# A change to a kernel

A Trainium2 kernel in Tile for eight cores. Each change is traced through the code before it is run; then its result is given, and at the end why.

## The inputs

From the reference program:

~~~python
D_MODEL = 2048
BATCH = 1
SEQ = 256
DEPTH = 2
N_EVEN = (DEPTH + 1) // 2
N_ODD = DEPTH // 2
NORM_EPS = 1e-6
NEG_INF = -1e30
FORCE_SCORE = 1e30
TINY = 1e-30
D_A = D_MODEL
A_DK = 128
A_HEADS = D_A // 128
A_DV = D_A // A_HEADS
A_QK = A_HEADS * A_DK
A_CHUNK = 64
D_B = D_MODEL
B_HEADS = 16
B_DH = D_B // B_HEADS
B_KV = 4
B_HPG = B_HEADS // B_KV
B_KVW = B_KV * B_DH
CMP_LEN = 32
CMP_STRIDE = 16
SEL_LEN = 64
SEL_TOPK = 16
WIN = 512
WIN_QB = 128
SEL_QB = 32
D_RNN = 2560
RG_BLOCKS = 10
RG_BS = D_RNN // RG_BLOCKS
CONV_W = 4
RG_C = 8.0
EVEN_SIZES = (A_QK, A_QK, D_A, D_A, D_B, B_KVW, B_KVW, B_KVW, B_KVW, B_KVW, B_KVW, 3 * B_HEADS, D_B)
EVEN_IN = sum(EVEN_SIZES)
EVEN_SPLIT_AT = tuple(int(v) for v in np.cumsum(EVEN_SIZES)[:-1])
EVEN_MIX = D_A + D_B
kernel_name = "hybrid_hgrn2_nsa_rglru_trunk"
_first_inputs = setup_float32
_narrow_inputs = setup_float32
~~~

The reference program's inputs, by name, type and shape, before any split over the cores:

~~~text
x: bfloat16 [1, 256, 2048]
norm_w: bfloat16 [2, 2048]
final_norm_w: bfloat16 [2048]
even_w_in: bfloat16 [1, 2048, 15408]
even_w_out: bfloat16 [1, 4096, 2048]
hgrn_lb_logits: bfloat16 [1, 2048]
hgrn_norm_w: bfloat16 [1, 2048]
cmp_pe_k: bfloat16 [1, 32, 128]
cmp_w1_k: bfloat16 [1, 4096, 128]
cmp_w2_k: bfloat16 [1, 128, 128]
cmp_pe_v: bfloat16 [1, 32, 128]
cmp_w1_v: bfloat16 [1, 4096, 128]
cmp_w2_v: bfloat16 [1, 128, 128]
odd_w_in: bfloat16 [1, 2048, 5120]
odd_w_out: bfloat16 [1, 2560, 2048]
rg_conv_w: bfloat16 [1, 4, 2560]
rg_conv_b: bfloat16 [1, 2560]
rg_w_a: bfloat16 [1, 10, 256, 256]
rg_b_a: bfloat16 [1, 2560]
rg_w_i: bfloat16 [1, 10, 256, 256]
rg_b_i: bfloat16 [1, 2560]
rg_lambda: bfloat16 [1, 2560]
~~~

## The kernel

This version passes the check below. Parts that the changes do not touch are left out, as marked.

~~~python
import contextlib
import ml_dtypes
import numpy as np
import concourse.bass as bass
from concourse import mybir
BF = mybir.dt.bfloat16
F32 = mybir.dt.float32
AF = mybir.ActivationFunctionType
ALU = mybir.AluOpType
AX = mybir.AxisListType
EPS = 1e-6
TINY = 1e-30
NEG = -1e30
SCALE = 128 ** -0.5
NC_ = 8
ALL8 = ("core_a", "core_b", "hbm")
GROUPS = [list(range(8))]
LEVELS = (1, 2, 4, 8, 16)
def input_shard_spec():
    return {
        "even_w_out": (None, None, ALL8),
        "odd_w_out": (None, None, ALL8),
        "cmp_w1_k": (None, ALL8, None),
        "cmp_w1_v": (None, ALL8, None),
        "cmp_pe_k": (None, ALL8, None),
        "cmp_pe_v": (None, ALL8, None),
        "hgrn_norm_w": (None, ALL8),
        "final_norm_w": (ALL8,),
    }
def _bf(a):
    return np.asarray(a, dtype=np.float32).astype(ml_dtypes.bfloat16)
# ... lines 32 to 52 left out
def kernel(tc, ins, outs):
# ... lines 54 to 56 left out
    V, S, G, T = nc.vector, nc.scalar, nc.gpsimd, nc.tensor
# ... lines 58 to 62 left out
    w_in1 = ins["odd_w_in"]
    quad = pid // 4
    lane = pid % 4
    grp = pid // 2
    with contextlib.ExitStack() as es:
        pool = es.enter_context(tc.tile_pool(name="main", bufs=1))
        psum = es.enter_context(tc.tile_pool(name="psum", bufs=8, space=bass.MemoryType.PSUM))
        SLOT = {
            "wi": "g3", "wg": "wf", "wbg": "wq", "wo0a": "wnq", "wo0b": "wf", "wo1": "wkv",
            "gate6": "xs", "w1sb": "gb", "gate2": "gb", "w1xc": "gc", "gate7": "gc", "mt": "xs", "gate5": "wnq", "w1xa": "xs",  "w1g": "g3", "gate1": "g1", "gate3": "g3", "gate4": "wkv",
            "yo0": "wnq", "yo1": "wf", "junka": "kd", "sgm": "sg", "fs": "sbg", "dg0": "KV", "rb0": "rb0",
            "thg0": "dm0", "thg1": "dm1", "thg2": "PT0", "z": "qself", "dg": "kself", "rb1": "K2_16", "m1": "A",
        }
        l1 = ["a0", "a1", "a2", "hh0", "hh1", "hh2", "tg0", "tg1", "tg2", "gg0", "gg1", "gg2", "x1t", "x2", "sq0", "sq1"]
        l0 = ["Q2_1", "K2_1", "Q2_2", "K2_2", "Q2_4", "K2_4", "f", "kd", "qd", "Q2_8", "K2_8", "Q2_16", "sg", "sbg", "KV", "cb"]
        SLOT.update(zip(l1, l0))
        def sb(name, shape, dt=BF):
            return pool.tile(shape, dt, name=name, tag=SLOT.get(name, name))
        def bank(dt=F32):
            return psum.tile([128, 512 if dt == F32 else 1024], dt, name="ps", tag="ps")
# ... lines 83 to 87 left out
        YW = 258
# ... lines 89 to 101 left out
        def gather(dst, src, **pat):
            s = free_sems.pop(0)
            d = dst if isinstance(dst, bass.AP) else dst[:]
            sr = src if isinstance(src, bass.AP) else src[:]
            inc = cc.remote_dma_broadcast_einops(d, sr, remote_sem=s, **(pat or {"repeat": "R p f -> S p R f"}))
            cc.wait_inc(s, inc, acquire=[d])
# ... lines 108 to 113 left out
        def warm(n):
            ps = psum.tile([128, 512], F32, name="ps", tag="ps")
            for i in range(n):
                T.matmul(ps[:, 0:128], onesr[:, 0:128], onesr[:, 0:128], start=True, stop=True)
# ... lines 118 to 125 left out
        def wslice(w, col, n):
            return w[0, :, bass.ds(col, n)].rearrange("(k p) c -> p k c", p=128)
        def load2(dst, src, n=4, pieces=None):
            k = dst.shape[1] // n
            for i in pieces or range(n):
                nc.sync.dma_start(out=dst[:, i * k:(i + 1) * k, 0:src.shape[2]], in_=src[:, i * k:(i + 1) * k, :])
# ... lines 132 to 139 left out
        prma = sb("prma", [16, 128])
        ch_o = (pid + quad) * 256
        ch_s = quad * 1024 + 1024 + pid * 64
        nc.scalar.dma_start(out=cst[:, 0:128], in_=bfc_d[:, 0:128])
        nc.scalar.dma_start(out=prma[0:16, :], in_=ins["norm_w"][0, :].rearrange("(k p) -> k p", p=128))
        nc.scalar.dma_start(out=cst[:, 128:], in_=bfc_d[:, 128:])
        nc.gpsimd.dma_start(out=lam_[:, 0:2], in_=ins["rg_lambda"][0, bass.ds(ch_o, 256)].rearrange("(k p) -> p k", p=128))
        nc.gpsimd.dma_start(out=lam_[0:64, 2:3], in_=ins["rg_lambda"][0, bass.ds(ch_s, 64)].rearrange("(k p) -> p k", p=64))
        ident = cst[:, 0:128]
        tri = cst[:, 128:256]
        m6 = cst[:, 256:448].rearrange("p (l t) -> p l t", l=6)
        blk = cst[:, 448:576].rearrange("p (j t) -> p j t", j=4)
        cneg = cst[:, 576:606].rearrange("p (t n) -> p t n", t=2)
        def load_out(dst, half):
            load2(dst, ins["even_w_out"][0, half * 2048:(half + 1) * 2048, :].rearrange("(k p) c -> p k c", p=128))
        wq = sb("wq", [128, 16, 256])
        wf = sb("wf", [128, 16, 262])
        wnq = sb("wnq", [128, 16, 256])
        load2(wkv, wslice(w_in0, 10240 + pid * 384, 384), pieces=[1, 2, 3])
        al = sb("al", [128, 260])
        nc.sync.dma_start(out=al[:], in_=al_d[bass.ds(pid, 1), :, :].rearrange("o p c -> p (o c)"))
        slope = al[:, 256:260].bitcast(F32)
        load2(wf, wslice(w_in0, 2048 + pid * 256, 256), n=2)
# ... lines 163 to 174 left out
        def prow(r, n, src):
            nc.gpsimd.dma_start(out=prm[r:r + n, :], in_=src)
        def prow_sh(r, n, src):
            nc.gpsimd.dma_start(out=prm[r:r + n, 0:64], in_=src)
        prow(R_PE, 4, ins["cmp_pe_k"][0])
        prow(R_PE + 4, 4, ins["cmp_pe_v"][0])
        prow(R_GAIN, 2, ins["hgrn_norm_w"][0].rearrange("(k p) -> k p", p=128))
        prow(R_NW1, 2, ins["norm_w"][1, bass.ds(pid * 256, 256)].rearrange("(k p) -> k p", p=128))
        for j in range(4):
            prow(R_CW + 2 * j, 2, ins["rg_conv_w"][0, j, bass.ds(ch_o, 256)].rearrange("(k p) -> k p", p=128))
        prow_sh(R_SH, 4, ins["rg_conv_w"][0, :, bass.ds(ch_s, 64)])
        prow(R_CB, 2, ins["rg_conv_b"][0, bass.ds(ch_o, 256)].rearrange("(k p) -> k p", p=128))
        prow_sh(R_SH + 4, 1, ins["rg_conv_b"][0:1, bass.ds(ch_s, 64)])
        for m in LEVELS:
            G.memset(Q2[m][:], 0.0)
# ... lines 190 to 192 left out
        A = sb("A", [128, 4, 128])
# ... lines 194 to 197 left out
        dum = sb("dum", [128, 2], F32)
        S.activation(dum[:, 0:1], onesf[:, 0:1], AF.Sqrt)
        sm = sb("sm", [128, 4, 3], F32)
        V.memset(sm[:], 1.0)
# ... lines 202 to 211 left out
        def acc(ps, c, w, w0, m, rhs, ks, first, last):
            for k in ks:
                T.matmul(ps[0:m, c:c + 256], w[:, k, w0:w0 + m], rhs(k), start=(first and k == ks[0]), stop=(last and k == ks[-1]))
        ALLK = list(range(16))
        h0 = lambda k: hT[:, k, :]
        kps = [bank() for _ in range(3)]
        def kv_part(q4, js=(0, 1, 2)):
            for j in js:
                acc(kps[j], 0, wkv, j * 128, 128, h0, ALLK[q4 * 4:(q4 + 1) * 4], q4 == 0, q4 == 3)
        for hf in range(2):
            if hf == 1:
                kv_part(0)
            for t in range(2):
                S.activation(junka[:], xs[:, t, hf * 1024:(hf + 1) * 1024], AF.Square, scale=2048 ** -0.5, accum_out=ssp[:, t, hf:hf + 1])
                for g in (2 * hf, 2 * hf + 1):
                    ps = bank(BF)
# ... lines 228 to 237 left out
        V.tensor_tensor(ss0[:], ssp[:, :, 0], ssp[:, :, 1], op=ALU.add)
        S.activation(ss0[:], ss0[:], AF.Sqrt, bias=epst[:, 0:1])
        V.reciprocal(r0[:], ss0[:])
        std = sb("std", [128, 2], F32)
# ... lines 242 to 244 left out
        def row_diag(name, r):
            rb = sb(name + "_b", [128, 2])
            rl = sb(name + "_l", [128, 2], F32)
            d = sb(name, [128, 2, 2, 128])
            V.tensor_copy(rb[:], r)
            for t in range(2):
                V.tensor_scalar(d[:, 0, t, :], ident, r[:, t:t + 1], None, op0=ALU.mult)
            V.tensor_tensor(rl[:], r, rb[:], op=ALU.subtract)
            for t in range(2):
                V.tensor_scalar(d[:, 1, t, :], ident, rl[:, t:t + 1], None, op0=ALU.mult)
            return d
        def row_bcast(ps, d):
            for i in range(2):
                T.matmul(ps[:, 0:256], onesr[:, 0:128], d[:, i, :, :].rearrange("p t c -> p (t c)"), start=(i == 0), stop=(i == 1))
# ... lines 259 to 263 left out
        V.scalar_tensor_tensor(lt[:], lam_[:], -1.0, lam_[:], op0=ALU.mult, op1=ALU.max)
        S.activation(lt[:], lt[:], AF.Exp, scale=-1.0)
        S.activation(lt[:], lt[:], AF.Ln, bias=1.0)
        S.activation(dum[:, 0:1], onesf[:, 0:1], AF.Sigmoid)
        def rstd_of(name, ssum, n, inv):
            ms = sb(name + "_ms", [128, n], F32)
            r = sb(name, [128, n], F32)
            G.tensor_scalar(ms[:], ssum, inv, EPS, op0=ALU.mult, op1=ALU.add)
            G.tensor_tensor(r[:], ms[:], mhalf[:, 0:n], op=ALU.pow)
            return r
        def proj_cm(ps, c, w, w0, m, rhs):
            acc(ps, c, w, w0, m, rhs, ALLK, True, True)
        def both(w):
            ps = bank()
            for h in range(2):
                proj_cm(ps, h * 256, w, h * 128, 128, h0)
            return ps
        def two(ap):
            return ap.rearrange("p (h t) -> p h t", h=2)
# ... lines 283 to 301 left out
        for g, n in enumerate(["rg_b_a", "rg_b_i"]):
            nc.gpsimd.dma_start(out=prb[2 * g:2 * g + 2, :], in_=ins[n][0, bass.ds(ch_o, 256)].rearrange("(k p) -> k p", p=128))
            nc.gpsimd.dma_start(out=prb[4 + g:5 + g, 0:64], in_=ins[n][0:1, bass.ds(ch_s, 64)])
        V.tensor_scalar(cng[:], lam_[:], -1.0, 0.0, op0=ALU.mult, op1=ALU.max)
        V.tensor_tensor(lt[:], lt[:], cng[:], op=ALU.add)
# ... lines 307 to 316 left out
        S.activation(fs[:], f[:], AF.Sigmoid)
        S.activation(kd[:], f[:], AF.Sigmoid, scale=-1.0)
        S.activation(dum[:, 0:1], onesf[:, 0:1], AF.Exp)
        wg = sb("wg", [128, 16, 256])
# ... lines 321 to 327 left out
        E = {1: f[:]}
# ... lines 329 to 333 left out
        for m in (32, 64, 128):
            Q2[m] = sb(f"Q2_{m}", [128, 512 // (2 * m), m])
            K2[m] = sb(f"K2_{m}", [128, 512 // (2 * m), m])
        def level(m, x, X2, half):
            nb = 512 // (2 * m)
            v = lambda tl: tl.rearrange("p (b two m) -> p b two m", two=2, m=m)
            xh = v(x[:])[:, :, half, :]
            dst = v(X2[m][:])[:, :, half, :] if m <= 16 else X2[m][:]
            if half == 0:
                G.tensor_copy(dst, xh)
            else:
                S.activation(dst, xh, AF.Copy)
            if m < 128:
                e = E[m].rearrange("p (b two) -> p b two", two=2)
                V.tensor_tensor(xh, xh, e[:, :, 1 - half:2 - half].to_broadcast([128, nb, m]), op=ALU.mult)
        level(1, kd, K2, 0)
        sgm = sb("sgm", [128, 512], F32)
        ps = both(wq)
        V.tensor_tensor(two(qd[:]), two(ps[:, 0:512]), rb0b, op=ALU.mult)
        S.activation(sgm[:], qd[:], AF.Tanh, scale=0.5)
        level(2, kd, K2, 0)
        V.scalar_tensor_tensor(qd[:], sgm[:], 1.0, qd[:], op0=ALU.add, op1=ALU.mult)
# ... lines 356 to 362 left out
        xo = sb("xo", [128, 2, 256])
        nc.sync.dma_start(out=xo[:], in_=ins["x"][0, :, bass.ds(pid * 256, 256)].rearrange("(t p) c -> p t c", p=128))
        level(8, kd, K2, 0)
        qT = sb("qT", [128, 2, 256])
# ... lines 367 to 377 left out
        def i_evac(t):
            S.activation(vh[:, t, :], ips[t][:, 0:256], AF.Copy, scale=r0h[:, t:t + 1])
            S.activation(gt[:, t, :], ips[t][:, 256:262], AF.Tanh, scale=r0h[:, t:t + 1])
        level(1, sgm, Q2, 1)
        level(16, kd, K2, 0)
# ... lines 383 to 387 left out
        KV = sb("KV", [128, 4, 256])
        for i in (1, 3, 0, 2):
            V.tensor_copy(KV[:, i, :], kvflat[:, bass.ds((8 + 4 * i + grp) * 256, 256)])
        pc = sb("pc", [128, 34], F32)
        V.tensor_copy(pc[:], prps[:, 0:34])
# ... lines 393 to 399 left out
        for s in range(2):
            for g in range(4):
                seg = kvflat[:, bass.ds(pid * 4 + (s * 4 + g) * 256, 228)]
                win = seg.rearrange("p (n x) -> p n x", x=4)
                G.tensor_tensor(
# ... lines 405 to 424 left out
        def score_mm(h, t):
            n = (t + 1) * 128
            qs = qT[:, h, t * 128:(t + 1) * 128]
            sps = bank()
            for b in range(2):
                reg = sps[:, b * 256:b * 256 + n]
                T.matmul(reg, qs, KV[:, 2 * b, 0:n], start=True, stop=True)
            score_ps[h, t] = sps
        def score(h, t):
            i = h * 2 + t
            n = (t + 1) * 128
            sps = score_ps[h, t]
            for b in range(2):
                reg = sps[:, b * 256:b * 256 + n]
                V.tensor_tensor_reduce(reg, reg, mt[:, h, t * 128:t * 128 + n], 1.0, -3e38, ALU.add, ALU.max, mx[:, i, b + 1:b + 2])
            V.tensor_scalar(nm[:, i, 1:3], mx[:, i, 1:3], -SCALE, None, op0=ALU.mult)
            pe_ = sb(f"pe{i}", [128, 2, 256])
            for b in range(2):
                S.activation(pe_[:, b, 0:n], sps[:, b * 256:b * 256 + n], AF.Exp, scale=SCALE, bias=nm[:, i, b + 1:b + 2], accum_out=sm[:, i, b + 1:b + 2])
            pex.append(pe_)
        def cmp_mm():
            ps = bank()
            for s in range(2):
                for l in range(4):
                    T.matmul(ps[:, s * 60:(s + 1) * 60], w1[s][:, l, :], cb[:, s, :, l], start=(l == 0), stop=(l == 3))
            return ps
        def cmp_send(ps):
            pm = sb("pm", [128, 8, 30], F32)
            pmv = pm[:].rearrange("p (g b) (s n) -> p g b s n", b=2, s=2)
            for s in range(2):
                S.activation(pmv[:, :, :, s, :], ps[:, s * 60:(s + 1) * 60].rearrange("p (g n) -> p g n", g=4).unsqueeze(2).to_broadcast([128, 4, 2, 15]), AF.Copy, scale=gate5[:, 0:1])
            gather(pall, pm, rearrange="R P S F -> S P R F")
        sg = sb("sg", [128, 2, 256], F32)
        gps_ = []
        def gate_mm(t):
            gps_.append(bank())
            for k in range(16):
                T.matmul(gps_[t][:, 0:256], hT[:, k, t * 128:(t + 1) * 128], wg[:, k, :], start=(k == 0), stop=(k == 15))
        def gate_act(t):
            S.activation(sg[:, t, :], gps_[t][:, 0:256], AF.Tanh, scale=r0h[:, t:t + 1])
        def gate_mul(t):
            V.scalar_tensor_tensor(sg[:, t, :], sg[:, t, :], 1.0, gps_[t][:, 0:256], op0=ALU.add, op1=ALU.mult)
# ... lines 467 to 484 left out
        def att_sum(h):
            dps = att_ps[h][0]
            dm = sb(f"dm{h}", [128, 2, 6, 32])
            V.tensor_tensor(dm[:], dps[:, 0:384].rearrange("p (s l t) -> p s l t", s=2, l=6), m6.unsqueeze(1).to_broadcast([128, 2, 6, 32]), op=ALU.mult)
            V.tensor_tensor(dm[:, :, 0:3, :], dm[:, :, 0:3, :], dm[:, :, 3:6, :], op=ALU.add)
            att_dm[h] = dm
        def att_place(h):
            dm = att_dm[h]
            yield V.tensor_tensor(dm[:, :, 0, :], dm[:, :, 0, :], dm[:, :, 1, :], op=ALU.add)
            for j in range(4):
                r = slice(j * 32, (j + 1) * 32)
                yield V.tensor_tensor(A[r, h * 2:h * 2 + 2, r], dm[r, :, 0, :], dm[r, :, 2, :], op=ALU.add)
        def att_copy(h):
            bps = att_ps[h][1]
            S.copy(A2[:, h, :], bps[:, 0:128])
            for j in range(2):
                S.copy(A[j * 64:j * 64 + 32, h * 2:h * 2 + 2, j * 64 + 32:j * 64 + 64], bps[j * 64:j * 64 + 32, 256:320].rearrange("p (s t) -> p s t", s=2))
            S.copy(A[0:64, h * 2:h * 2 + 2, 64:128], bps[0:64, 128:256].rearrange("p (s t) -> p s t", s=2))
        def weights():
            V.tensor_scalar(gt[:], gt[:], 0.5, 0.5, op0=ALU.mult, op1=ALU.add)
            V.reciprocal(cf[:, :, 1:3], sm[:, :, 1:3])
            c = cf[:, :, 1:3].rearrange("p (h t) b -> p h t b", h=2)
            V.tensor_tensor(c, c, gt[:].rearrange("p t (h c) -> p h t c", h=2)[:, :, :, 1:3], op=ALU.mult)
        def weigh(h, t, pool_side=False):
            n = (t + 1) * 128
            if pool_side:
                p_ = pex[h * 2 + t][:, :, 0:n]
                G.tensor_tensor(p_, p_, cf[:, h * 2 + t, 1:3].unsqueeze(2).to_broadcast([128, 2, n]), op=ALU.mult)
            else:
                for b in range(2):
                    p_ = pex[h * 2 + t][:, b, 0:n]
                    V.tensor_scalar(p_, p_, cf[:, h * 2 + t, b + 1:b + 2], None, op0=ALU.mult)
# ... lines 517 to 520 left out
        def cmp_sum():
            V.tensor_reduce(hid[:].rearrange("p s n -> p (s n)"), pall[:].rearrange("p r n -> p n r"), axis=AX.X, op=ALU.add)
            S.activation(hs[:], hid[:], AF.Tanh, scale=0.5)
        def cmp_hidden():
            V.scalar_tensor_tensor(hb[:], hs[:], 1.0, hid[:], op0=ALU.add, op1=ALU.mult)
        def cmp_out_mm():
            ps = bank()
            T.matmul(ps[:, 0:15], w2[0][:], hb[:, 0, :], start=True, stop=True)
            T.matmul(ps[0:15, 128:256], hb[:, 1, :], w2[1][:], start=True, stop=True)
            return ps
        def cmp_out_evac(ps):
            V.tensor_scalar(kcT[:], ps[:, 0:15], 0.5, None, op0=ALU.mult)
            V.tensor_scalar(vc[0:15, :], ps[0:15, 128:256], 0.5, None, op0=ALU.mult)
# ... lines 534 to 536 left out
        def cmp_score_mm():
            cps = bank()
            for h in range(2):
                for t in range(2):
                    i = h * 2 + t
                    T.matmul(cps[:, i * 16:i * 16 + 15], qT[:, h, t * 128:(t + 1) * 128], kcT[:], start=True, stop=True)
            return cps
        def cmp_softmax(cps, other):
            next(other)
            V.tensor_tensor(csc[:], cps[:, 0:64].rearrange("p (i n) -> p i n", n=16)[:, :, 0:15], ct[:, :, 0:15], op=ALU.add)
            next(other)
            V.tensor_reduce(mx[:, :, 0:1], csc[:], axis=AX.X, op=ALU.max)
            next(other)
            V.tensor_scalar(nm[:, :, 0:1], mx[:, :, 0:1], -SCALE, 1e27, op0=ALU.mult, op1=ALU.min)
            list(other)
            for i in range(4):
                S.activation(pcx[:, i, :], csc[:, i, :], AF.Exp, scale=SCALE, bias=nm[:, i, 0:1], accum_out=sm[:, i, 0:1])
        def cmp_weigh():
            V.tensor_scalar(sm[:, :, 0:1], sm[:, :, 0:1], 1e-20, None, op0=ALU.max)
            yield V.reciprocal(cf[:, :, 0:1], sm[:, :, 0:1])
            c = cf[:, :, 0:1].rearrange("p (h t) o -> p h t o", h=2)
            V.tensor_tensor(c, c, gt[:].rearrange("p t (h c) -> p h t c", h=2)[:, :, :, 0:1], op=ALU.mult)
            V.tensor_tensor(pcb[:], pcx[:], cf[:, :, 0:1].to_broadcast([128, 4, 15]), op=ALU.mult)
        def cmp_pT():
            tps = bank(BF)
            for i in range(4):
                T.transpose(tps[0:15, i * 128:(i + 1) * 128], pcb[:, i, :], ident)
            V.tensor_copy(PTc[0:15, :], tps[0:15, 0:512])
        PTs = {}
        pt_ps = {}
        def prob_t(h):
            P0, P1 = pex[2 * h], pex[2 * h + 1]
            tps = pt_ps[h] = bank(BF)
            for b in range(2):
                T.transpose(tps[:, b * 384:b * 384 + 128], P0[:, b, 0:128], ident)
                T.transpose(tps[:, b * 384 + 128:b * 384 + 256], P1[:, b, 0:128], ident)
                T.transpose(tps[:, b * 384 + 256:b * 384 + 384], P1[:, b, 128:256], ident)
        def prob_evac(h):
            PT = PTs[h] = sb(f"PT{h}", [128, 2, 384])
            S.activation(PT[:].rearrange("p b n -> p (b n)"), pt_ps[h][:, 0:768], AF.Copy)
# ... lines 577 to 582 left out
        def av_mm(h):
            ops_[h] = o_ = bank()
            vs = lambda s: vh[:, s, h * 128:(h + 1) * 128]
            T.matmul(o_[:, 128:256], A2[:, h, :], vs(0), start=True, stop=False)
            T.matmul(o_[:, 128:256], A[:, h * 2 + 1, :], vs(1), start=False, stop=True)
            T.matmul(o_[:, 0:128], A[:, h * 2, :], vs(0), start=True, stop=True)
        ro = {}
        def o_norm(h):
            for t in range(2):
                S.activation(ojk[:], ops_[h][:, t * 128:(t + 1) * 128], AF.Square, scale=std[:, t:t + 1], accum_out=oss[:, h * 2 + t:h * 2 + t + 1])
        def o_rstd(h):
            ms = sb(f"oms{h}", [128, 2], F32)
            ro[h] = r = sb(f"ro{h}", [128, 2], F32)
            G.tensor_tensor(ms[:], oss[:, 2 * h:2 * h + 2], eps0[:], op=ALU.add)
            G.tensor_tensor(r[:], ms[:], mhalf[:, 0:2], op=ALU.pow)
        def yt_(h):
            for t in range(2):
                V.scalar_tensor_tensor(yt[:, t * 2 + h, :], ops_[h][:, t * 128:(t + 1) * 128], ro[h][:, t:t + 1], sg[:, t, h * 128:(h + 1) * 128], op0=ALU.mult, op1=ALU.mult)
        def ytT(h):
            aps[h] = bank(BF)
            for t in range(2):
                T.transpose(aps[h][:, t * 128:(t + 1) * 128], yt[:, t * 2 + h, :], ident)
        def mixa_(h):
            V.tensor_scalar(mixa[:, h * 256:(h + 1) * 256], aps[h][:, 0:256], col(R_GAIN + h), 0.5, op0=ALU.mult, op1=ALU.mult)
            gather(mixa_all[h], mixa[:, h * 256:(h + 1) * 256])
# ... lines 608 to 610 left out
        def bg_mm(h, ks):
            if ks[0] == 0:
                bgp.append(bank())
            acc(bgp[h], 0, wbg, h * 128, 128, h0, ks, ks[0] == 0, ks[-1] == 15)
        def bg_act(h):
            o = slice(h * 256, (h + 1) * 256)
            V.tensor_tensor(bsg[:, o], bgp[h][:, 0:256], rb0[:], op=ALU.mult)
            S.activation(sbg[:, o], bsg[:, o], AF.Tanh, scale=0.5)
        def bg_mul(h):
            o = slice(h * 256, (h + 1) * 256)
            V.scalar_tensor_tensor(sbg[:, o], sbg[:, o], 1.0, bsg[:, o], op0=ALU.add, op1=ALU.mult)
        mixb = sb("mixb", [128, 512])
        def pv_mm(h):
            PT = PTs[h]
            ops2 = bank()
            T.matmul(ops2[:, 0:256], vc[:], PTc[:, h * 256:(h + 1) * 256], start=True, stop=False)
            for b in range(2):
                T.matmul(ops2[:, 0:256], Vt[:, b, 0, :], PT[:, b, 0:256], start=False, stop=False)
                T.matmul(ops2[:, 128:256], Vt[:, b, 1, :], PT[:, b, 256:384], start=False, stop=(b == 1))
            return ops2
        def mixb_(h, ops2):
            o = slice(h * 256, (h + 1) * 256)
            V.scalar_tensor_tensor(mixb[:, o], ops2[:, 0:256], gate6[:, 0:1] if h else 0.5, sbg[:, o], op0=ALU.mult, op1=ALU.mult)
            gather(mixb_all[h], mixb[:, o])
# ... lines 635 to 647 left out
        gate_mm(0)
        att_mm(0)
        att_mm(1)
        att_copy(0)
        gate_act(0)
        att_copy(1)
        att_sum(0)
        list(att_place(0))
        weights()
        weigh(0, 0, True)
        weigh(1, 0, True)
        cmp_sum()
        weigh(0, 1)
        gate_mm(1)
        gate_act(1)
        S.activation(Vt[:].rearrange("p b t v -> p (b t v)"), vtps[:, 0:512], AF.Copy)
        wo0b = sb("wo0b", [128, 16, 256])
        load_out(wo0b, 1)
        w1x_src = w_in1[0, :, bass.ds((pid + quad) * 256, 256)].rearrange("(k two p) c -> two p k c", two=2, p=128)
        w1s_src = [
            w_in1[0, :, bass.ds(o + quad * 1024 + 1024 + pid * 64, 64)].rearrange("(k two p) c -> two p k c", two=2, p=128) for o in (0, 2560)
        ]
        w1s = []
        def load_w1s(half):
            w1s.append(sb(f"w1s{'ab'[half]}", [128, 8, 128]))
            for i in range(2):
                nc.sync.dma_start(out=w1s[half][:, :, i * 64:(i + 1) * 64], in_=w1s_src[i][half])
        load_w1s(0)
        bg_mm(0, ALLK[:4])
        cmp_hidden()
        weigh(1, 1, True)
        prob_t(0)
        prob_evac(0)
        av_mm(0)
        ps = cmp_out_mm()
        att_sum(1)
        o_norm(0)
        o_rstd(0)
        cmp_out_evac(ps)
        bg_mm(0, ALLK[4:8])
        cps = cmp_score_mm()
        prob_t(1)
        cmp_softmax(cps, att_place(1))
        bg_mm(0, ALLK[8:12])
        av_mm(1)
        bg_mm(0, ALLK[12:])
        o_norm(1)
        prob_evac(1)
        gate_mul(0)
        gate_mul(1)
        yt_(0)
        bg_mm(1, ALLK[:3])
        ytT(0)
        o_rstd(1)
        step = cmp_weigh()
        next(step)
        mixa_(0)
        list(step)
        bg_mm(1, ALLK[3:10])
        bg_act(0)
        yt_(1)
        cmp_pT()
        bg_mm(1, ALLK[10:])
        ytT(1)
        bg_mul(0)
        mixa_(1)
        mb0 = pv_mm(0)
        mixb_(0, mb0)
        bg_act(1)
        mb1 = pv_mm(1)
        bg_mul(1)
        mixb_(1, mb1)
        cwd = sb("cwd", [128, 3, 4, 128])
        for j in range(4):
            for e in range(2):
                G.tensor_scalar(cwd[:, e, j, :], ident, col(R_CW + 2 * j + e), None, op0=ALU.mult)
            G.tensor_scalar(cwd[0:64, 2, j, 0:64], cst[0:64, 0:64], shc(j), None, op0=ALU.mult)
        w1xa = sb("w1xa", [128, 8, 256])
        load2(w1xa, w1x_src[0], n=2)
        xTo = sb("xTo", [128, 2, 256], F32)
        ps = bank(BF)
        for c in range(2):
            for t in range(2):
                T.transpose(ps[:, c * 256 + t * 128:c * 256 + (t + 1) * 128], xo[:, t, c * 128:(c + 1) * 128], ident)
        T.transpose(ps[:, 512:518], prb[:, :], cst[0:6, 0:6])
        S.activation(xTo[:].rearrange("p c t -> p (c t)"), ps[:, 0:512], AF.Copy)
        hgb = sb("hgb", [128, 6], F32)
        V.tensor_scalar(hgb[:], ps[:, 512:518], 0.5, None, op0=ALU.mult)
        xnw = sb("xnw", [128, 2, 256], F32)
        for c in range(2):
            V.tensor_scalar(xnw[:, c, :], xTo[:, c, :], col(R_NW1 + c), None, op0=ALU.mult)
        gate4 = sb("gate4", [128, 1], F32)
        V.memset(gate4[:], 0.5)
        gate3 = sb("gate3", [128, 1], F32)
        V.memset(gate3[:], 1.0)
        yps = [bank(), bank()]
        x1T = sb("x1T", [128, 2, 256], F32)
        z = sb("z", [128, 2, 256])
        sq = [sb(f"sq{c}", [128, 256]) for c in range(2)]
        def ya(c, h):
            for r in range(8):
                T.matmul(yps[c][:, 0:256], wo0a[:, 2 * r + h, c * 128:(c + 1) * 128], mixa_all[h][:, r, :], start=(r == 0 and h == 0), stop=False)
        ya(0, 0)
        ya(1, 0)
        ya(0, 1)
        S.activation(dum[:, 0:1], onesf[:, 0:1], AF.Sqrt)
        for c in range(2):
            for h in range(2):
                for r in range(8):
                    T.matmul(yps[c][:, 0:256], wo0b[:, 2 * r + h, c * 128:(c + 1) * 128], mixb_all[h][:, r, :], start=False, stop=(h == 1 and r == 7))
            if c == 0:
                ya(1, 1)
            if c == 1:
                V.tensor_tensor(x1T[:, c, :], yps[c][:, 0:256], xTo[:, c, :], op=ALU.add)
            V.scalar_tensor_tensor(z[:, c, :], yps[c][:, 0:256], col(R_NW1 + c), xnw[:, c, :], op0=ALU.mult, op1=ALU.add)
            gather(zall[c], z[:, c, :])
            if c == 0:
                V.tensor_tensor(x1T[:, c, :], yps[c][:, 0:256], xTo[:, c, :], op=ALU.add)
            S.activation(sq[c][:], x1T[:, c, :], AF.Square, **({} if c else dict(scale=gate2[:, 0:1])))
            if c == 0:
                load_w1s(1)
                w1xb = sb("w1xb", [128, 4, 256])
                nc.sync.dma_start(out=w1xb[:], in_=w1x_src[1][:, 0:4, :])
        w1x = [w1xa[:, i, :] for i in range(8)] + [w1xb[:, i, :] for i in range(4)]
        w1sl = [w1s[i // 8][:, i % 8, :] for i in range(16)]
        def z1(i):
            return zall[i // 8][:, i % 8, :]
        def wsel(w, i, w0):
            return w[i][:, w0:w0 + 128] if isinstance(w, list) else w[:, 2 * (i % 8) + i // 8, w0:w0 + 128]
        def acc1(ps, w, w0, half, a=0, b=8):
            for i in range(half * 8 + a, half * 8 + b):
                T.matmul(ps[:, 0:256], wsel(w, i, w0), z1(i), start=(i == 0), stop=(i == 15))
        sps_, xps, gps = bank(), [bank(), bank()], [bank(), bank()]
        acc1(sps_, w1sl, 0, 0)
        acc1(xps[0], w1x, 0, 0, 0, 2)
        ssps = bank()
        for t in range(2):
            for c in range(2):
                T.matmul(ssps[:, t:t + 1], sq[c][:, t * 128:(t + 1) * 128], onesr[:, 0:1], start=(c == 0), stop=(c == 1))
        ss1 = sb("ss1", [128, 2], F32)
        V.tensor_scalar(ss1[:], ssps[:, 0:2], gate3[:, 0:1], gate7[:, 0:1], op0=ALU.mult, op1=ALU.mult)
        gather(ss1_all, ss1)
        acc1(xps[0], w1x, 0, 0, 2, 8)
        w1xc = sb("w1xc", [128, 4, 256])
        nc.sync.dma_start(out=w1xc[:], in_=w1x_src[1][:, 4:8, :])
        w1x += [w1xc[:, i, :] for i in range(4)]
        w1g = sb("w1g", [128, 16, 256])
        load2(w1g, wslice(w_in1, 2560 + (pid + quad) * 256, 256))
        wga = [sb(f"wg{n}", [128, 2, 256]) for n in "ai"]
        wgs = [sb(f"wgs{n}", [64, 4, 64]) for n in "ai"]
        for i, n in enumerate("ai"):
            src = ins[f"rg_w_{n}"]
            nc.sync.dma_start(out=wga[i][:], in_=src[0, bass.ds(pid + quad, 1), :, :].rearrange("o (k p) e -> p (o k) e", p=128))
            nc.sync.dma_start(
                out=wgs[i][:],
                in_=src[0, bass.ds(quad * 5 + 4, 1), :, bass.ds(lane * 64, 64)].rearrange("o (k p) e -> p (o k) e", p=64),
            )
        acc1(xps[1], w1x, 128, 0)
        acc1(sps_, w1sl, 0, 1)
        def rstd_fast(name, ssum, n):
            ms = sb(name + "_ms", [128, n], F32)
            r = sb(name, [128, n], F32)
            S.activation(ms[:], ssum, AF.Sqrt, scale=1.0 / 2048, bias=epst[:, 0:1])
            V.reciprocal(r[:], ms[:])
            return r
        ssr1 = sb("ssr1", [128, 2], F32)
        V.tensor_reduce(ssr1[:], ss1_all[:].rearrange("p r t -> p t r"), axis=AX.X, op=ALU.add)
        r1 = rstd_fast("r1", ssr1[:], 2)
        S.activation(dum[:, 0:1], onesf[:, 0:1], AF.Exp)
        dg = row_diag("dg", r1[:])
        sx = sb("sx", [128, 256], F32)
        S.activation(sx[:], sps_[:, 0:256], AF.Copy)
        acc1(xps[0], w1x, 0, 1, 0, 4)
        bcps = bank()
        row_bcast(bcps, dg)
        acc1(xps[0], w1x, 0, 1, 4, 8)
        rb1 = sb("rb1", [128, 256], F32)
        NP = [128, 128, 64]
        xp = [sb(f"xp{e}", [NP[e], 259]) for e in range(3)]
        for e in range(3):
            G.memset(xp[e][:, 0:3], 0.0)
        xc = [sb(f"xc{e}", [NP[e], 256]) for e in range(3)]
        gg = [sb(f"gg{e}", [NP[e], 256], F32) for e in range(3)]
        m1 = sb("m1", [128, 512])
        m1s = sb("m1s", [64, 256])
        xq = sb("xq", [64, 4, 256])
        xsf = mbt[0:64, 0:2048]
        tg = [sb(f"tg{e}", [NP[e], 2, 256], F32) for e in range(3)]
        aa = [sb(f"a{e}", [NP[e], 256], F32) for e in range(3)]
        th = [sb(f"thg{e}", [NP[e], 256], F32) for e in range(3)]
        hh = [sb(f"hh{e}", [NP[e], 256], F32) for e in range(3)]
        mdst = [m1[:, 0:256], m1[:, 256:512], m1s[:]]
        def conv(e):
            n = NP[e]
            ps = bank()
            for j in range(4):
                T.matmul(ps[0:n, 0:256], cwd[0:n, e, j, 0:n], xp[e][:, j:j + 256], start=(j == 0), stop=(j == 3))
            b = col(R_CB + e) if e < 2 else shc(4)
            S.activation(xc[e][:], ps[0:n, 0:256], AF.Identity, bias=b)
        gate_ps = {}
        def gate_in(e, g):
            n = NP[e]
            if g == 0:
                gate_ps[e] = [bank(), bank()]
            reg = gate_ps[e][g][0:n, 0:256]
            if e < 2:
                for k in range(2):
                    T.matmul(reg, wga[g][:, k, e * 128:(e + 1) * 128], xc[k][:], start=(k == 0), stop=(k == 1))
            else:
                for k in range(4):
                    T.matmul(reg, wgs[g][:, k, :], xq[:, k, :], start=(k == 0), stop=(k == 3))
        def gate_tanh(e, g):
            n = NP[e]
            c = 2 * g + e if e < 2 else 4 + g
            S.activation(tg[e][:, g, :], gate_ps[e][g][0:n, 0:256], AF.Tanh, scale=0.5, bias=hgb[0:n, c:c + 1])
        def la_(e):
            n = NP[e]
            V.tensor_scalar(tg[e][:, 0, :], tg[e][:, 0, :], hcn[0:n, e:e + 1], hcn[0:n, e:e + 1], op0=ALU.mult, op1=ALU.add)
        def ig(e):
            V.scalar_tensor_tensor(tg[e][:, 1, :], tg[e][:, 1, :], 1.0, xc[e][:], op0=ALU.add, op1=ALU.mult)
        def gate_exp(e):
            S.activation(aa[e][:], tg[e][:, 0, :], AF.Exp)
        def a2(e):
            V.tensor_tensor(tg[e][:, 0, :], aa[e][:], aa[e][:], op=ALU.mult)
            V.tensor_scalar(tg[e][:, 0, :], tg[e][:, 0, :], 1.0, 0.0, op0=ALU.subtract, op1=ALU.min)
        def gev(e):
            p0, src = (64, sx) if e == 2 else (0, gps[e])
            n = NP[e]
            V.tensor_tensor(gg[e][:], src[p0:p0 + n, 0:256], rb1[p0:p0 + n, :], op=ALU.mult)
        def silu_tanh(e, sc=0.5):
            S.activation(th[e][:], gg[e][:], AF.Tanh, scale=sc[0:NP[e]] if e == 2 else sc)
        def silu_mul(e):
            if e < 2:
                V.scalar_tensor_tensor(gg[e][:], th[e][:], 1.0, gg[e][:], op0=ALU.add, op1=ALU.mult)
            else:
                G.tensor_tensor(th[e][:], th[e][:], gg[e][:], op=ALU.mult)
                G.tensor_tensor(gg[e][:], th[e][:], gg[e][:], op=ALU.add)
        def sqrt_(e):
            S.activation(tg[e][:, 0, :], tg[e][:, 0, :], AF.Sqrt, scale=-1.0)
        def scan_in(e):
            V.scalar_tensor_tensor(tg[e][:, 0, :], tg[e][:, 0, :], 0.25, tg[e][:, 1, :], op0=ALU.mult, op1=ALU.mult)
        def scan_(e):
            V.tensor_tensor_scan(hh[e][:], aa[e][:], tg[e][:, 0, :], 0.0, op0=ALU.mult, op1=ALU.add)
        def uscan(e):
            scan_in(e)
            scan_(e)
        def fin(e, eng):
            eng.tensor_tensor(mdst[e], hh[e][:], gg[e][:], op=ALU.mult)
            gather(m1_all[e] if e < 2 else m1s_all, mdst[e])
        V.tensor_tensor(xp[2][:, 3:259], sx[0:64, :], bcps[0:64, 0:256], op=ALU.mult)
        V.tensor_copy(rb1[:], bcps[:, 0:256])
        V.tensor_tensor(xp[0][:, 3:259], xps[0][:, 0:256], rb1[:], op=ALU.mult)
        acc1(xps[1], w1x, 128, 1, 0, 2)
        conv(2)
        gather(xcs_all, xc[2])
        acc1(xps[1], w1x, 128, 1, 2, 8)
        gev(2)
        V.tensor_tensor(xp[1][:, 3:259], xps[1][:, 0:256], rb1[:], op=ALU.mult)
        conv(0)
        silu_tanh(2, gate4[:, 0:1])
        conv(1)
        wo1 = sb("wo1", [128, 16, 256])
        wo1s = sb("wo1s", [64, 8, 256])
        for q in range(2):
            row = q * 1280
            nc.sync.dma_start(out=wo1[:, q * 8:(q + 1) * 8, :], in_=ins["odd_w_out"][0, row:row + 1024, :].rearrange("(k p) c -> p k c", p=128))
            nc.sync.dma_start(out=wo1s[:, q * 4:(q + 1) * 4, :], in_=ins["odd_w_out"][0, row + 1024:row + 1280, :].rearrange("(k p) c -> p k c", p=64))
        fw = sb("fw", [128, 256])
        nc.sync.dma_start(out=fw[:], in_=ins["final_norm_w"][:].unsqueeze(0).to_broadcast([128, 256]))
        acc1(gps[0], w1g, 0, 0, 0, 4)
        for e in range(2):
            for g in range(2):
                gate_in(e, g)
        gate_tanh(0, 0)
        gate_tanh(0, 1)
        V.tensor_copy(xq[:].rearrange("p r t -> p (r t)"), xsf[:, bass.ds(quad * 1024, 1024)])
        la_(0)
        gate_tanh(1, 0)
        la_(1)
        silu_mul(2)
        for g in range(2):
            gate_in(2, g)
        acc1(gps[0], w1g, 0, 0, 4, 8)
        acc1(gps[0], w1g, 0, 1)
        for half in range(2):
            acc1(gps[1], w1g, 128, half)
        gate_exp(0)
        gate_tanh(1, 1)
        gate_tanh(2, 0)
        ig(0)
        la_(2)
        gate_tanh(2, 1)
        gate_exp(1)
        gate_exp(2)
        a2(0)
        a2(2)
        ig(2)
        G.tensor_tensor(tg[1][:, 0, :], aa[1][:], aa[1][:], op=ALU.mult)
        G.tensor_tensor(hh[1][:], tg[1][:, 1, :], xc[1][:], op=ALU.mult)
        G.tensor_tensor(tg[1][:, 1, :], hh[1][:], xc[1][:], op=ALU.add)
        for e in (2, 0):
            sqrt_(e)
        gev(0)
        scan_in(2)
        V.tensor_scalar(tg[1][:, 0, :], tg[1][:, 0, :], 1.0, 0.0, op0=ALU.subtract, op1=ALU.min)
        scan_(2)
        fin(2, G)
        scan_in(0)
        gev(1)
        scan_(0)
        silu_tanh(0)
        silu_tanh(1)
        silu_mul(0)
        sqrt_(1)
        fin(0, V)
        silu_mul(1)
        uscan(1)
        fin(1, V)
        x1t = sb("x1t", [128, 2, 256], F32)
        ps = bank()
        for t in range(2):
            for c in range(2):
                T.transpose(ps[:, t * 256 + c * 128:t * 256 + (c + 1) * 128], x1T[:, c, t * 128:(t + 1) * 128], idf[:])
        S.activation(x1t[:].rearrange("p t c -> p (t c)"), ps[:, 0:512], AF.Copy)
        S.activation(dum[:, 0:1], onesf[:, 0:1], AF.Sqrt)
        x2 = sb("x2", [128, 2, 256], F32)
        x2j = sb("x2j", [128, 256])
        ops3 = [bank(), bank()]
        warm(24)
        def out1(e, t):
            for r in range(8):
                if e < 2:
                    T.matmul(ops3[t][:, 0:256], m1_all[e][:, r, t * 128:(t + 1) * 128], wo1[:, 2 * r + e, :], start=False, stop=(r == 7 and e == 1))
                else:
                    T.matmul(ops3[t][:, 0:256], m1s_all[:, r, t * 128:(t + 1) * 128], wo1s[:, r, :], start=(r == 0), stop=False)
        for e in (2, 0):
            for t in range(2):
                out1(e, t)
        for t in range(2):
            out1(1, t)
            V.tensor_tensor(x2[:, t, :], ops3[t][:, 0:256], x1t[:, t, :], op=ALU.add)
            ybf = sb(f"yb{t}", [128, YW // 2], F32)
            yb = ybf[:].bitcast(BF)
            S.activation(x2j[:], x2[:, t, :], AF.Square, accum_out=ybf[:, 128:129])
            V.tensor_tensor(yb[:, 0:256], x2[:, t, :], fw[:], op=ALU.mult)
            gather(y_all32[:, t], ybf)
        for t in range(2):
            ssr2 = sb(f"ssr2{t}", [128, 1], F32)
            V.tensor_reduce(ssr2[:], y_all32[:, t, :, 128], axis=AX.X, op=ALU.add)
            r2 = rstd_fast(f"r2{t}", ssr2[:], 1)
            yo = sb(f"yo{t}", [128, 2048])
            for eng, a, b in ((V, 0, 4), (S, 6, 8), (V, 4, 6)):
                dst = yo[:, a * 256:b * 256].rearrange("p (r c) -> p r c", c=256)
                src = y_all[t][:, a:b, 0:256]
                if eng is V:
                    V.tensor_scalar(dst, src, r2[:, 0:1], None, op0=ALU.mult)
                else:
                    S.activation(dst, src, AF.Copy, scale=r2[:, 0:1])
                nc.sync.dma_start(out=out[0, t * 128:(t + 1) * 128, a * 256:b * 256], in_=yo[:, a * 256:b * 256])
~~~

## The check

Each version is built for the chip and then run in the instruction-level simulator with its race detector on. The run must end, and the outputs must be finite and agree with the reference within bounds. A version can fail by a data race, a semaphore race, a deadlock, NaN or inf, wrong values, a read of memory that it has not written, or a refusal by the build. The simulator fills memory that was never written with NaN and refuses most reads of bytes that still belong to an earlier tile. Tile gives a tile its slot at its first write; tiles of one tag take their slots in the order in which the code first writes them, while other ready work may be reordered; a deadlock over slots is found when the kernel is built.

## Change 1, to the kernel above

~~~diff
--- before.py
+++ after.py
@@ -845,14 +845,13 @@
             b = col(R_CB + e) if e < 2 else shc(4)
             S.activation(xc[e][:], ps[0:n, 0:256], AF.Identity, bias=b)
         gate_ps = {}
-        def gate_in(e, g):
+        def gate_in(e, g, k=0):
             n = NP[e]
-            if g == 0:
+            if g == 0 and k == 0:
                 gate_ps[e] = [bank(), bank()]
             reg = gate_ps[e][g][0:n, 0:256]
             if e < 2:
-                for k in range(2):
-                    T.matmul(reg, wga[g][:, k, e * 128:(e + 1) * 128], xc[k][:], start=(k == 0), stop=(k == 1))
+                T.matmul(reg, wga[g][:, k, e * 128:(e + 1) * 128], xc[k][:], start=(k == 0), stop=(k == 1))
             else:
                 for k in range(4):
                     T.matmul(reg, wgs[g][:, k, :], xq[:, k, :], start=(k == 0), stop=(k == 3))
@@ -883,9 +882,9 @@
                 G.tensor_tensor(th[e][:], th[e][:], gg[e][:], op=ALU.mult)
                 G.tensor_tensor(gg[e][:], th[e][:], gg[e][:], op=ALU.add)
         def sqrt_(e):
-            S.activation(tg[e][:, 0, :], tg[e][:, 0, :], AF.Sqrt, scale=-1.0)
-        def scan_in(e):
-            V.scalar_tensor_tensor(tg[e][:, 0, :], tg[e][:, 0, :], 0.25, tg[e][:, 1, :], op0=ALU.mult, op1=ALU.mult)
+            S.activation(tg[e][:, 0, :], tg[e][:, 0, :], AF.Sqrt, scale=-0.0625)
+        def scan_in(e, eng=V):
+            eng.tensor_tensor(tg[e][:, 0, :], tg[e][:, 0, :], tg[e][:, 1, :], op=ALU.mult)
         def scan_(e):
             V.tensor_tensor_scan(hh[e][:], aa[e][:], tg[e][:, 0, :], 0.0, op0=ALU.mult, op1=ALU.add)
         def uscan(e):
@@ -902,9 +901,9 @@
         gather(xcs_all, xc[2])
         acc1(xps[1], w1x, 128, 1, 2, 8)
         gev(2)
+        silu_tanh(2, gate4[:, 0:1])
         V.tensor_tensor(xp[1][:, 3:259], xps[1][:, 0:256], rb1[:], op=ALU.mult)
         conv(0)
-        silu_tanh(2, gate4[:, 0:1])
         conv(1)
         wo1 = sb("wo1", [128, 16, 256])
         wo1s = sb("wo1s", [64, 8, 256])
@@ -914,54 +913,53 @@
             nc.sync.dma_start(out=wo1s[:, q * 4:(q + 1) * 4, :], in_=ins["odd_w_out"][0, row + 1024:row + 1280, :].rearrange("(k p) c -> p k c", p=64))
         fw = sb("fw", [128, 256])
         nc.sync.dma_start(out=fw[:], in_=ins["final_norm_w"][:].unsqueeze(0).to_broadcast([128, 256]))
-        acc1(gps[0], w1g, 0, 0, 0, 4)
-        for e in range(2):
+        silu_mul(2)
+        for k in range(2):
             for g in range(2):
-                gate_in(e, g)
+                for e in range(2):
+                    gate_in(e, g, k)
+        V.tensor_copy(xq[:].rearrange("p r t -> p (r t)"), xsf[:, bass.ds(quad * 1024, 1024)])
+        for g in range(2):
+            gate_in(2, g)
+        for half in range(2):
+            acc1(gps[0], w1g, 0, half)
+        for half in range(2):
+            acc1(gps[1], w1g, 128, half)
         gate_tanh(0, 0)
-        gate_tanh(0, 1)
-        V.tensor_copy(xq[:].rearrange("p r t -> p (r t)"), xsf[:, bass.ds(quad * 1024, 1024)])
         la_(0)
         gate_tanh(1, 0)
         la_(1)
-        silu_mul(2)
-        for g in range(2):
-            gate_in(2, g)
-        acc1(gps[0], w1g, 0, 0, 4, 8)
-        acc1(gps[0], w1g, 0, 1)
-        for half in range(2):
-            acc1(gps[1], w1g, 128, half)
+        gate_tanh(0, 1)
         gate_exp(0)
-        gate_tanh(1, 1)
         gate_tanh(2, 0)
-        ig(0)
+        a2(0)
         la_(2)
         gate_tanh(2, 1)
         gate_exp(1)
         gate_exp(2)
-        a2(0)
+        ig(0)
+        G.tensor_tensor(tg[1][:, 0, :], aa[1][:], aa[1][:], op=ALU.mult)
         a2(2)
         ig(2)
-        G.tensor_tensor(tg[1][:, 0, :], aa[1][:], aa[1][:], op=ALU.mult)
-        G.tensor_tensor(hh[1][:], tg[1][:, 1, :], xc[1][:], op=ALU.mult)
-        G.tensor_tensor(tg[1][:, 1, :], hh[1][:], xc[1][:], op=ALU.add)
-        for e in (2, 0):
+        gev(0)
+        V.tensor_scalar(tg[1][:, 0, :], tg[1][:, 0, :], 1.0, 0.0, op0=ALU.subtract, op1=ALU.min)
+        for e in (2, 0, 1):
             sqrt_(e)
-        gev(0)
+        silu_tanh(0)
+        gate_tanh(1, 1)
         scan_in(2)
-        V.tensor_scalar(tg[1][:, 0, :], tg[1][:, 0, :], 1.0, 0.0, op0=ALU.subtract, op1=ALU.min)
+        scan_in(0, G)
         scan_(2)
-        fin(2, G)
-        scan_in(0)
+        fin(2, V)
+        scan_(0)
         gev(1)
-        scan_(0)
-        silu_tanh(0)
         silu_tanh(1)
         silu_mul(0)
-        sqrt_(1)
         fin(0, V)
+        ig(1)
+        scan_in(1)
+        scan_(1)
         silu_mul(1)
-        uscan(1)
         fin(1, V)
         x1t = sb("x1t", [128, 2, 256], F32)
         ps = bank()
~~~

### Trace

1. The hunks in order.
 - `gate_in` takes `k=0`. It allocates the two `gate_ps[e]` banks (tag `ps`) only at `g == 0 and k == 0`, and issues one matmul per call for `e < 2`.
 - `sqrt_` uses scale -0.0625. `scan_in` becomes a plain product in `tg[e][:, 0, :]` and takes an engine.
 - `silu_tanh(2, gate4)` moves ahead of the `xp[1]` product and `conv(0)`. It touches `th[2]`, `gg[2]` and `gate4` (tag `wkv`).
 - `silu_mul(2)` moves up. The `gate_in` loops become k, g, e. `xq` and `gate_in(2, g)` move up. Both whole `gps` groups follow.
 - The chain of tanh, exp, square, sqrt and scan is reordered. `a2(1)` stays split between G and V. The G form of `ig(1)` is replaced by `ig(1)` on V, `scan_in(0)` goes to G, and `fin(2)` goes to V. `uscan(1)` is unrolled.

2. `gate_in` trips. k=0, g=0, e=0 allocates `gate_ps[0]`, and e=1 allocates `gate_ps[1]`. At g=1 the condition is false, so existing banks are used. At k=1, g=0 the condition `g == 0 and k == 0` is false, so the lists are not replaced.
 First writes run `[0][0]`, `[1][0]`, `[0][1]`, `[1][1]`. Each gets `start=(k == 0)` on its first matmul and `stop=(k == 1)` on its second.
 For `gate_in(2, g)` the default k=0 lets g=0 allocate. The inner `for k in range(4)` rebinds k only after that test, and start/stop follow 0 and 3. Contents and flags are right.

3. Do four open accumulation groups damage one another? The Trainium skill says a starting matmul clears the written bits of its own 2 KiB bank in the quadrants it writes. A `bank()` is 512 fp32 values, 2048 bytes, one whole bank. The four groups lie in four banks, so no start clears another's bits. A reader such as `gate_tanh(0, 0)` reads its own bank, after k=1 has written it, while later matmuls write other banks. This closes at `[bank(), bank()]`.

4. PSUM slots. `gps` banks are named early but first written in `acc1(gps[0], ...)`, now after the gates. The order of first writes is conv banks, four gate banks, two more for e=2, `gps[0]`, `gps[1]`. That is 6 + 2 = 8 against `bufs=8`.
 Can an earlier holder block the eighth? `sps_` is last read by `sx`, `xps[0]` and `xps[1]` by the `xp` products, `bcps` by the `rb1` copy, and the conv banks by `xc[e]`. All of these are needed before the gate matmuls anyway. In addition, the gate banks drain through `gate_tanh` (0,0), (1,0) and others, which need nothing from `gps`. No cycle forms. The bank of the `x1t` transposes, `warm` and `ops3` come after these readers and wait only on tanh or `gev` reads. Closed.

5. PE order and cross-core waits. `gate_in(2, 0)` reads `xq`, copied from `xsf`, which waits for the gather of `xc[2]`. That gather is issued after `conv(2)`, earlier in the code and on all cores, and needs nothing after it. So PE and V may stall there, but each core has already issued its send. The `xq` copy on V precedes `la_(0)`, and nothing that feeds the gather lies behind it. No deadlock.

6. The moved e=2 silu. `gev(2)` writes `gg[2]` from `sx` and `rb1`; `silu_tanh(2, ...)` follows directly and reads it; `silu_mul(2)` on G follows with th*gg, then +gg. The order is right. For tag `wkv`, `gate4` is last read by `silu_tanh(2)`, and `wo1` is first written afterwards, so the slot passes forward as intended. `sc[0:NP[e]]` gives 64 rows of the 0.5 column.

7. Arithmetic for the scan input. Before: sqrt(1 - a²), then times 0.25, then times `tg[e][:, 1, :]`. After: sqrt(0.0625(1 - a²)) = 0.25 sqrt(1 - a²), then the product. 0.0625 is 2^-4, an even power, so the root scales by exactly 2^-2. The operand is at most 0 by `op1=ALU.min`, so the scaled input is never below zero and no NaN arises. Every one of the three `scan_in` calls follows its own `sqrt_`, so no factor is lost or doubled.

8. e=0 and e=2 data order.
 - e=0: `gate_tanh(0, 0)`, `la_(0)`, `gate_tanh(0, 1)`, `gate_exp(0)` reading the logarithm, `a2(0)` overwriting it, `ig(0)`, `sqrt_(0)`, `scan_in(0, G)`, `scan_(0)`. Each read has its writer before it.
 - e=2: tanh (2,0), `la_(2)`, tanh (2,1), exp, `a2`, `ig`, sqrt, `scan_in`, `scan_`. The same holds.
 - Is G legal in `scan_in(0, G)`? Its operands are fp32 SBUF slices of `tg[0]`. The skill's ban concerns PSUM, which is not involved. The V/S/G dependencies go through tracked tiles.

9. e=1. `gate_tanh(1, 0)`, `la_(1)`, `gate_exp(1)`, then G writes the square into `tg[1][:, 0, :]`, V subtracts 1 and clips, and `sqrt_(1)` reads it. `gate_tanh(1, 1)` now follows the sqrt. The old G pair made (tanh·xc)+xc in `tg[1][:, 1, :]`. Does something still do that? `ig(1)` does, through (tg+1)·xc, after the tanh and before `scan_in(1)`. Dropping the G scratch leaves `hh[1]` first written by its scan, a full write of 128 by 256. Tag `Q2_4` has no other layer-1 tile. Closed.

10. Outputs. `fin(2, V)` reads `hh[2]` after `scan_(2)` and `gg[2]` after `silu_mul(2)`. `silu_tanh(0)` follows `gev(0)`, and `silu_mul(0)` precedes `fin(0, V)`. `gev(1)`, `silu_tanh(1)` and `silu_mul(1)` precede `fin(1, V)`. V's SBUF pairs start in the same quadrant: partition 0 here, 64 for both inputs in `gev(2)`.

11. Gathers and semaphores. `free_sems.pop(0)` is called in the order xcs, e=2, e=0, e=1, as before, so each semaphore keeps its transfer. Might a remote write reach a buffer still being read? The allocations of `m1_all`, `m1s_all` and `y_all` are left out. In the printed lines no read has moved from before a gather's send to after it. The `zall` reads for `gps` already followed the xcs send, and must still finish before `fin(0)` or `fin(1)` through `gev`. So a later `y_all` send, which needs every core's m1, keeps the same ordering. Nothing printed opens a race.

12. Weighing. No certain or possible fault was found. The riskiest access is the interleaved accumulation in four banks with all eight slots taken, closed by the one-time allocation under `g == 0 and k == 0` and by tanh reads that free banks independently of `gps`. A remaining risk sits in the unseen buffer layout. The forecast is that the version passes.

Verdict before the run: it passes the check (chance of passing: 91 in 100).

### Result

The version passed the check.

## Why change 1 passed

A near version read memory that it had not written, or went out of bounds:

~~~text
concourse.bass_interp.WorkerFailure: Worker process crashed during simulation: 2 (exit code 1), 3 (exit code 1), 4 (exit code 1), 5 (exit code 1), 6 (exit code 1), 7 (exit code 1), 8 (exit code 1)
Worker 2 raised RuntimeError: Attempt to read data for sbuf tensor gg1_1284 (id: 169) accessed memory that's potentially conflicting with
- K2_8_158 (line 80, id: 21)
(The other workers' errors are in this exception's `raised`, and on stderr.)
~~~

From that version to this one:

~~~diff
--- before.py
+++ after.py
@@ -948,5 +948,4 @@
         silu_tanh(0)
         gate_tanh(1, 1)
-        silu_tanh(1)
         scan_in(2)
         scan_in(0, G)
@@ -955,4 +954,5 @@
         scan_(0)
         gev(1)
+        silu_tanh(1)
         silu_mul(0)
         fin(0, V)
~~~

The change reorders the e=1 chain heavily, and its easiest break is the first write of `gg[1]`. By `SLOT.update(zip(l1, l0))`, `gg1` takes tag `K2_8`, so until `gev(1)` writes it, those bytes belong to the layer-0 tile `K2_8`. Tile gives a slot at the first write, and a read placed ahead of that write has no producer to wait for.

This version keeps `gev(1)` before `silu_tanh(1)`, and `silu_mul(1)` and `fin(1, V)` after both. The near version put `silu_tanh(1)` right after `gate_tanh(1, 1)`, ahead of `gev(1)`. Its `S.activation(th[e][:], gg[e][:], AF.Tanh, ...)` then read `gg[1]` unwritten. The message names exactly that pair: a read of `gg1_1284` conflicting with `K2_8_158`. The only lines that differ move this call below `gev(1)`.

The deciding rule, that the simulator refuses most reads of a tile whose bytes still belong to an earlier tile because its own first write has not come, comes from the code's order, the check's stated rules on slots and reads, and the message.

Two other risks close in the code: the two banks of each `gate_ps[e]` are allocated once under `g == 0 and k == 0`, and a scale of -0.0625 under the root stands for the old factor 0.25 on an operand clipped at 0.

On a chip. No chip run of this version is shown, and a pass in the simulator leaves that open.

The trace in hindsight. Step 10 holds the deciding order, `gev(1)` before `silu_tanh(1)`, but only as a list ending in `fin(1, V)`; it did not name the shared tag `K2_8`, and step 12 ranked the PSUM banks as riskiest instead.

Step 11 is false where it says "no read has moved from before a gather's send to after it": the e=1 product's reads of `xc[1]` and `tg[1][:, 1, :]` stood before `fin(2, G)` and now stand after `fin(0, V)`. These are local tiles. Step 12 also says too much with "tanh reads that free banks independently of `gps`": in the code's order `gate_tanh(1, 1)` stands behind `silu_tanh(0)` on the same engine, and that call reads `gg[0]`, which `gev(0)` makes from `gps[0]`. No cycle follows, since the four gate banks, the two for e=2 and the two `gps` banks fit the eight slots together.

Steps 11 and 12 rest on left-out layouts of the gathered buffers. The result settles the doubt about slot deadlock when the kernel is built and, for the simulator only, the doubts about that layout and gather races.

To carry over. When a reorder moves calls of small helpers in a kernel whose tiles share tags, check for each tile that the helper writing it first still stands before every helper that reads it.
